# A change to a kernel

A Trainium2 kernel in raw Bass. Each change is traced through the code before it is run; then its result is given, and at the end why.

## The inputs

From the reference program:

~~~python
D_MODEL = 1024
BATCH = 1
SEQ = 512
DEPTH = 2
DEC_BATCH = 8
DEC_SEQ = 1
PAST_LEN = 1024
PAGE_SIZE = 128
N_EVEN = (DEPTH + 1) // 2
N_ODD = DEPTH // 2
POOL_WIDTH = D_MODEL // 2
POOL_GROUPS = 4
POOL_GROUP_DIM = POOL_WIDTH // POOL_GROUPS
POOL_WINDOWS = (2, 4, 8, 16)
POOL_STATE = max(POOL_WINDOWS) - 1
RET_HEADS = 4
RET_QK_DIM = 64
RET_V_DIM = (D_MODEL - POOL_WIDTH) // RET_HEADS
RET_CHUNK = 128
ROPE_BASE = 10000.0
RET_QK = RET_HEADS * RET_QK_DIM
RET_V = RET_HEADS * RET_V_DIM
AB_IN = POOL_WIDTH + 2 * RET_QK + 2 * RET_V
FOX_HEADS = 16
FOX_HEAD_DIM = D_MODEL // FOX_HEADS
FOX_BLOCK = 128
FOX_IN = 3 * D_MODEL + FOX_HEADS
N_MEM = 256
MEM_HEADS = 4
MEM_HEAD_DIM = D_MODEL // MEM_HEADS
N_GROUPS = 4
EXPERTS_PER_GROUP = 4
N_EXPERTS = N_GROUPS * EXPERTS_PER_GROUP
EXPERT_HIDDEN = D_MODEL // 4
TOP_K_FINE = 2
DEEPNORM_ALPHA = (2 * DEPTH) ** 0.25
DEEPNORM_BETA = (8 * DEPTH) ** -0.25
LN_EPS = 1e-5
kernel_name = 'hybrid_pool_retention_fox_hmoe_step'
~~~

The reference program's inputs, by name, type and shape:

~~~text
x_prompt: float32 [1, 512, 1024]
x_sample: float32 [8, 1, 1024]
mem_prompt: float32 [1, 256, 1024]
state_pool: float32 [1, 8, 15, 512]
state_ret: float32 [1, 8, 4, 64, 128]
cache_fox_k: float32 [1, 80, 128, 16, 64]
cache_fox_v: float32 [1, 80, 128, 16, 64]
cache_fox_logf: float32 [1, 80, 128, 16]
cache_mem_k: float32 [2, 8, 256, 4, 256]
cache_mem_v: float32 [2, 8, 256, 4, 256]
page_table: int32 [8, 8]
ln_g: float32 [2, 3, 1024]
ln_b: float32 [2, 3, 1024]
ab_w_in: float32 [1, 1024, 2048]
pool_w: float32 [1, 4, 128, 128]
pool_scale: float32 [1, 512]
ret_gn_g: float32 [1, 512]
ab_w_o: float32 [1, 1024, 1024]
fox_w_in: float32 [1, 1024, 3088]
fox_b_f: float32 [1, 16]
fox_w_o: float32 [1, 1024, 1024]
mem_wq: float32 [2, 1024, 1024]
mem_wkv: float32 [2, 1024, 2048]
mem_wo: float32 [2, 1024, 1024]
moe_w_gc: float32 [2, 1024, 4]
moe_b_gc: float32 [2, 4]
moe_w_gf: float32 [2, 4, 1024, 4]
moe_b_gf: float32 [2, 4, 4]
moe_w_up: float32 [2, 16, 1024, 256]
moe_w_gate: float32 [2, 16, 1024, 256]
moe_w_down: float32 [2, 16, 256, 1024]
~~~

## The kernel

This version passes the check below. Parts that the changes do not touch are left out, as marked.

~~~python
from contextlib import ExitStack
import numpy as np
import concourse.bass as bass
from concourse import mybir
P = 128
D = 1024
KT = D // P
SEQ = 512
NS = 8
T = SEQ + NS
HALF = T // 2
NCH = SEQ // P
NMEM = 256
NT = NCH + 1
# ... lines 15 to 36 left out
class Projections:
# ... lines 38 to 40 left out
        for name, tiles, kind in PHASES:
# ... lines 42 to 52 left out
    def groups(self, name):
        s = self.start[name]
        return [(g, m, h) for g, (nm, m, h) in enumerate(self.seq) if nm == name]
    def out(self, name, half=None, tiles=range(24)):
        a = v = 0
        for g, (nm, m, h) in enumerate(self.seq):
# ... lines 59 to 87 left out
def constants():
    c, at = [], {}
    def put(name, a):
        a = np.asarray(a, np.float32)
        full = np.zeros((P, a.shape[1]), np.float32)
        full[:a.shape[0]] = a
        at[name] = (sum(x.shape[1] for x in c), a.shape[1])
        c.append(full)
    i = np.arange(P)
    f = np.float32
    put("ident", np.eye(P))
    put("ones", np.ones((P, P)))
    put("meanD", np.full((P, P), 1.0 / D))
    put("meanH", np.full((P, P), 1.0 / P))
    put("causal", np.where(i[None, :] <= i[:, None], 0.0, MB))
    put("before", i[:, None] < i[None, :])
    rot = np.zeros((P, P))
    for o in range(P):
        rot[o + 32 if o % 64 < 32 else o - 32, o] = -1.0 if o % 64 < 32 else 1.0
    put("rot", rot)
    inv = f(10000.0) ** (-np.arange(32, dtype=f) / f(32))
    pos = np.concatenate([np.arange(SEQ), np.full(NS, 1024)]).astype(f)
    ang = inv[i % 32][:, None] * pos[None, :]
    put("cos", np.cos(ang.astype(f)))
    put("sin", np.sin(ang.astype(f)))
    lg = np.log(1.0 - 2.0 ** (-5.0 - np.arange(4)))
    dist = i[None, :] - i[:, None]
    put("decay", np.concatenate([np.where(dist >= 0, np.exp(lg[h] * np.maximum(dist, 0)), 0) / 8 for h in range(4)], 1))
    put("kdec", np.concatenate([np.repeat((np.exp(lg[h] * (127.0 - i)) / 8)[:, None], 64, 1) for h in range(4)], 1))
    hp = np.stack([lg[2 * q + (i >= 64)] for q in range(2)], 1)
    put("qdec", np.concatenate([np.exp(hp[:, q:q + 1] * (i + 1.0)[None, :]) for q in range(2)], 1))
    put("gam128", np.exp(hp * 128.0))
    put("gam1", np.exp(hp))
    win = np.zeros((120, 4 * NS))
    for g, w in enumerate((2, 4, 8, 16)):
        for b in range(NS):
            for t in range(15):
                win[15 * b + t, g * NS + b] = float(t >= 16 - w)
    put("win", win)
    rc = np.zeros((P, 64))
# ... lines 128 to 133 stand in the diff
    put("iota", np.repeat(i[None, :], P, 0))
    tok = np.zeros((P, NT))
    val = np.ones((P, NT))
    for t in range(NT):
        tok[:, t] = t * P + i
    tok[NS:, NCH] = 0
    val[NS:, NCH] = 0
    put("token", tok)
    put("valid", val)
    put("first", np.repeat(np.array([[4.0, 3.0, 2.0, 1.0]]), P, 0))
    put("eps", np.full((P, 1), EPS))
    put("one", np.full((P, 1), 1.0))
# ... lines 146 to 152 stand in the diff
        return nc.dram_tensor(name, shape, f32, kind="Internal").ap()
    x_rows = [scratch(f"x_rows{l}", [T, D]) for l in range(2)]
    y_rows = [scratch(f"y_rows{l}", [NBLK * P, D]) for l in range(2)]
    ctx = ExitStack()
    with ctx:
        def sb(name, shape, dt=f32):
            return ctx.enter_context(nc.sbuf_tensor(name, shape, dt))
        sems = {}
        def S(name):
            if name not in sems:
                sems[name] = ctx.enter_context(nc.semaphore(name))
            return sems[name]
        W = sb("W", [P, 8, 2048])
        X = sb("X", [P, KT, T])
        BIG = sb("BIG", [P, 2 * KT * T])
        O = sb("O", [P, KT, T])
        TMP = sb("TMP", [P, KT, T])
        TOK = sb("TOK", [P, NT * D])
        MKV = sb("MKV", [P, 4 * D])
# ... lines 172 to 178 stand in the diff
        SLOT = sb("SLOT", [P, 2 * NT], i32)
        PS = ctx.enter_context(nc.psum_tensor("PS", [P, 8 * 512], f32))
        def bank(i, n=1):
            return PS[:, i * 512:(i + n) * 512]
        def cst(name, rows=P):
            s, n = CONST_AT[name]
            return CS[0:rows, s:s + n]
        def view(t, start, *dims):
            n = int(np.prod(dims))
            flat = t[:, start:start + n]
            if len(dims) == 1:
                return flat
            names = "abcd"[:len(dims)]
            return flat.rearrange(f"p ({' '.join(names)}) -> p {' '.join(names)}", **dict(zip(names[1:], dims[1:])))
        def bc(ap, axis, n):
            return ap.unsqueeze(axis).to_broadcast(list(ap.shape[:axis]) + [n] + list(ap.shape[axis:]))
        TMPF = TMP[:, :, :].rearrange("p a b -> p (a b)")
        OF = O[:, :, :].rearrange("p a b -> p (a b)")
        HT_ = view(BIG, 0, 16, T)
        ident = cst("ident")
        ident16 = CS[0:16, CONST_AT["ident"][0]:CONST_AT["ident"][0] + 16]
        ones = cst("ones")
        U = view(TMPF, 0, 4, 536)
        ROPE_T = view(TMPF, 2144, 2, HALF)
        QDEC = view(TMPF, 2664, 2, SEQ)
        W1 = view(MKV, 0, 4, 536)
        W2 = view(MKV, 2144, 3, 536)
        DIFF = view(BIG, 12 * T, 4, T)
        K_TOK = view(TOK, 0, NCH, 256)
        V_TOK = view(TOK, 1024, NCH, 512)
        SC = view(TOK, 3072, 2, 512)
        KVS = view(TOK, 4096, 768)
        STATE_POOL = O[0:120, 4, 0:512]
        POOLW = view(W[:, 7, :], 0, 4, P)
        SR = view(W[:, 6, :], 0, 2, NS, P)
        KDIAG = view(MKV, 0, NS, 256)
        RO = O[:, 4:8, :]
        ST = view(EX, 0, 2, 2, P)
        HN = view(BIG, 12 * T, 2, 2, HALF)
        MEMT = view(TOK, 0, KT, NMEM)
        MK = view(MKV, 0, KT, NMEM)
        MV = view(MKV, 2048, 2, D)
        XG = view(BIG, 0, 2, D)
        XGT = view(BIG, 2048, 2, KT, P)
        HID = view(BIG, 4096, 2, 256)
        HIDT = view(BIG, 4608, 2, 2, P)
        YB = view(BIG, 5120, 2, D)
        YG = view(OF, 0, 2, 2, D)
        LNG, LNB = view(MKV, 0, D), view(MKV, D, D)
        XT = view(TOK, 0, NT, D)
        WG, BG = view(SM, 0, KT, 20), view(SM, 160, 20)
        WF = view(SM, 180, KT, 16)
        SQ = view(SM, 628, 8, 2)
# ... lines 232 to 240 stand in the diff
        MPT = view(BIG, KT * T + 512, 2, 2, SEQ)
        FP_ = view(EX, 0, 2, 512)
        FPT = view(MKV, 0, 2, NCH, SEQ)
        QBLK = view(TOK, 4 * D, NS, P)
        VROWS = TOK[0:NS, 4 * D:5 * D]
        CUM = view(OF, 0, 2, D)
        LGX = view(OF, 4 * T, 2, D)
        PTX = view(TMPF, 0, 2, PAGES, P)
        HEADS = view(TMPF, 2 * D, D)
        VNEW = view(TMPF, 3 * D, D)
        PM = view(TMPF, 0, 2, NMEM)
        PTM = view(TMPF, 512, 2, 2, P)
        HEADS_M = view(TMPF, D, D)
        def page_in(k, n):
            return S(f"page{k}"), 16 * (n + (4 if k % 2 == 0 else 0))
        def sample_in(l, j, n):
            return S(f"page{2 * j}"), 16 * (n + (4 + 2 * PAGES) * l)
        def page(n):
            return W[:, 4 + n // 2, n % 2 * D:(n % 2 + 1) * D]
        def sample(j):
            return W[:, 4 + j, :]
        Wl = [W[:, s, :].rearrange("p (k n) -> p k n", k=KT) for s in range(6)]
        Wd = [W[:, s, :].rearrange("p (k n) -> p k n", k=2) for s in range(6)]
        w_src = {"ab_in": a["ab_w_in"], "ab_o": a["ab_w_o"], "fox_in": a["fox_w_in"], "fox_o": a["fox_w_o"]}
        for l in range(2):
            w_src[f"kv{l}"], w_src[f"mq{l}"], w_src[f"mo{l}"] = a["mem_wkv"][l], a["mem_wq"][l], a["mem_wo"][l]
# ... lines 267 to 399 left out
        def _(pe):
            def mm(out, lhsT, rhs, start=True, stop=True, **kw):
                return nc.tensor.matmul(out, lhsT, rhs, start=start, stop=stop, **kw)
            def proj(name, src, ready, hooks={}, n=HALF):
                for pos, (g, m, h) in enumerate(PROJ.groups(name)):
# ... lines 405 to 409 left out
                    for k in range(KT):
                        if name in ("kv0", "kv1") and m >= 8:
                            last = mm(bank(g % 4)[:, 0:BW], src[:, k, (m % 2) * P:(m % 2 + 1) * P], w[:, k, :], k == 0, k == KT - 1)
                        else:
                            last = mm(bank(g % 4)[:, 0:n], w[:, k, (m % 2) * P:(m % 2 + 1) * P],
# ... lines 415 to 418 left out
            def transposes(name, i, parts):
# ... lines 420 to 423 left out
                for c0, src in parts:
                    k, m = src.shape[0], src.shape[1]
                    last = nc.tensor.transpose(bank(4 + n % 2)[0:m, c0:c0 + k], src, ident[0:k, 0:k])
                last.then_inc(S("tr_acc"), 1)
            def ln_mean(q, h):
                pe.wait_ge(S("ln_sum"), 2 * q + 1)
                mm(bank(6)[:, 0:HALF], cst("meanD"), XSUM).then_inc(S("ln_mean"), 1)
# ... lines 431 to 434 left out
            def ln_var(q, h):
# ... lines 436 to 438 left out
                mm(bank(7)[:, 0:HALF], cst("meanD"), XSUM).then_inc(S("ln_var"), 1)
# ... lines 440 to 457 left out
            for r in range(8):
                if r >= 2:
                    pe.wait_ge(S("rope_used"), r - 1)
                mm(bank(6 + r % 2)[:, 0:HALF], cst("rot"), HT_[:, r // 2, (r % 2) * HALF:(r % 2 + 1) * HALF]).then_inc(S("rope_acc"), 1)
# ... lines 462 to 470 left out
            for g in range(4):
                last = mm(bank(6)[:, g * NS:(g + 1) * NS], STATE_POOL[:, g * P:(g + 1) * P], cst("win", 120)[:, g * NS:(g + 1) * NS])
            last.then_inc(S("win_acc"), 1)
            pe.wait_ge(S("pool_diff"), 1)
            for u in range(8):
                if u >= 2:
                    pe.wait_ge(S("pool_out"), u - 1)
                mm(bank(6 + u % 2)[:, 0:HALF], POOLW[:, u // 2, :], DIFF[:, u // 2, (u % 2) * HALF:(u % 2 + 1) * HALF]).then_inc(S("pool_acc"), 1)
# ... lines 479 to 481 left out
            for c in range(NCH):
# ... lines 483 to 485 left out
                for h in (0, 2, 1, 3):
                    r = slice(64 * (h % 2), 64 * (h % 2) + 64)
                    last = mm(bank(6 - h % 2)[:, (h // 2) * P:(h // 2 + 1) * P], HT_[r, 2 + h // 2, cols], HT_[r, h // 2, cols])
# ... lines 489 to 491 left out
                for h in range(4):
                    r = slice(64 * (h % 2), 64 * (h % 2) + 64)
                    last = mm(bank(4)[r, (h // 2) * P:(h // 2 + 1) * P], K_TOK[:, c, h * 64:(h + 1) * 64], V_TOK[:, c, h * P:(h + 1) * P])
# ... lines 495 to 498 left out
                for h in (0, 2, 1, 3):
                    r = slice(64 * (h % 2), 64 * (h % 2) + 64)
                    o_ = bank(7 - 4 * (h % 2))[:, (h // 2) * P:(h // 2 + 1) * P]
                    last = mm(o_, V_TOK[:, c, h * P:(h + 1) * P], SC[:, c % 2, h * P:(h + 1) * P], True, c == 0)
                    if c >= 1:
                        last = mm(o_, ST[r, (c - 1) % 2, h // 2, :], QDEC[r, h // 2, cols], False, True)
# ... lines 505 to 508 left out
            for b in range(NS):
                for h in range(4):
                    r = slice(64 * (h % 2), 64 * (h % 2) + 64)
                    last = mm(bank(4 + b // 2)[r, (2 * (b % 2) + h // 2) * P:(2 * (b % 2) + h // 2 + 1) * P],
# ... lines 513 to 515 left out
            for h in (0, 2, 1, 3):
                for b in range(NS):
                    r = slice(64 * (h % 2), 64 * (h % 2) + 64)
                    last = mm(bank(3 - h % 2)[:, (h // 2) * NS + b:(h // 2) * NS + b + 1], SR[r, h // 2, b, :], HT_[r, h // 2, SEQ + b:SEQ + b + 1])
            last.then_inc(S("rs_o"), 1)
            pe.wait_ge(S("rs_o_out"), 2)
            for u in range(9):
                if u < 8:
                    if u >= 2:
                        pe.wait_ge(S("hn_cent"), u - 1)
                    mm(bank(4 + u % 2)[:, 0:HALF], cst("meanH"), RO[:, u // 2, (u % 2) * HALF:(u % 2 + 1) * HALF]).then_inc(S("hn_mean"), 1)
                if u >= 1:
# ... lines 528 to 531 left out
                    mm(bank(6 + v % 2)[:, 0:HALF], cst("meanH"), HN[:, v % 2, 0, :]).then_inc(S("hn_var"), 1)
# ... lines 533 to 537 left out
            for l in range(2):
                if l == 1:
# ... lines 540 to 543 left out
                    for h in range(2):
                        for k in range(KT):
                            last = mm(bank(6 + h)[0:16, 0:HALF], WF[:, k, :], X[:, k, h * HALF:(h + 1) * HALF], k == 0, k == KT - 1)
                        last.then_inc(S("f_acc"), 1)
                    def logf_rows():
                        pe.wait_ge(S("logf"), 1)
                        for t in range(NT):
                            w = P if t < NCH else NS
                            last = nc.tensor.transpose(bank(6)[0:w, t * 16:(t + 1) * 16], FZ[:, t * P:t * P + w], ident16)
                        last.then_inc(S("logf_rows"), 1)
                    def key_quad(i):
# ... lines 555 to 557 left out
                        if i == PAGES:
                            pe.wait_ge(S("logf_out"), 1)
                        for j in range(4):
                            pe.wait_ge(*page_in(i % 2 * 4 + j, i // 2 + 1))
                        for f in range(KT):
                            for j in range(4):
                                last = mm(bank(4 + 2 * s_ + c // 4)[32 * j:32 * j + 16, c % 4 * P:(c % 4 + 1) * P],
                                          QBLK[:, 4 * s_ + j, f * 16:(f + 1) * 16], page(i % 2 * 4 + j)[:, f * P:(f + 1) * P], f == 0, f == KT - 1)
                        last.then_inc(S("qk"), 1)
                    def new_logits():
                        wait_out(pe, "fox_in", None, range(16))
                        pe.wait_ge(S("qk_out"), 1)
                        for s_ in range(2):
                            for f in range(KT):
                                for j in range(4):
                                    b = 4 * s_ + j
                                    mm(bank(4)[32 * j:32 * j + 16, s_:s_ + 1], QBLK[:, b, f * 16:(f + 1) * 16], HT_[:, 8 + f, SEQ + b:SEQ + b + 1],
                                       f == 0, f == KT - 1)
                        for j in range(4):
                            last = mm(bank(4)[32 * j:32 * j + 16, 2:4], ident16[:, 0:16], FZ[:, SEQ + j:T:4])
                        last.then_inc(S("new_acc"), 1)
                    proj("fox_in", X, lambda m, h, pos: None, {5: logf_rows, 36: new_logits, **{17 + 2 * i: lambda i=i: key_quad(i) for i in range(16)}})
                    wait_out(pe, "fox_in")
                    pe.wait_ge(S("new_out"), 1)
                    pe.wait_ge(S("qk_out"), 2)
                    to_rows("fv", TMP, range(NCH))
# ... lines 584 to 590 stand in the diff
                        r = slice(64 * (h % 2), 64 * (h % 2) + 64)
                        n = (qt + 1) * P
                        if u >= 2:
# ... lines 594 to 601 stand in the diff
                        if u >= 2:
                            pe.wait_ge(S("fa_te"), u - 1)
                        for k in range(qt + 1):
                            last = nc.tensor.transpose(bank(4 + u % 2)[:, k * P:(k + 1) * P], FP_[:, u % 2, k * P:(k + 1) * P], ident)
                        last.then_inc(S("fa_t"), 1)
                    def values(h):
                        pe.wait_ge(S("fa_te"), 4 * h + 4)
                        if h >= 4:
                            pe.wait_ge(S("fa_out"), h - 3)
                        o_ = bank(h // 2 % 2)
                        r = slice(64 * (h % 2), 64 * (h % 2) + 64)
                        for k in range(NCH):
                            last = mm(o_[r, k * P:SEQ], TOK[:, k * D + h * 64:k * D + (h + 1) * 64], FPT[:, h % 2, k, k * P:SEQ], k == 0, k == NCH - 1)
                        last.then_inc(S("fa_o"), 1)
                    def flip_pages(g):
                        pe.wait_ge(S("fs_p"), 3)
                        if g >= 2:
                            pe.wait_ge(S("ptx"), g - 1)
                        for c in range(4):
                            last = nc.tensor.transpose(bank(2 + g % 2)[:, c * P:(c + 1) * P], LGX[:, g // 2, (g % 2 * 4 + c) * P:(g % 2 * 4 + c + 1) * P], ident)
                        last.then_inc(S("ptx_acc"), 1)
                    def value_quad(i):
                        s_, c = divmod(i, PAGES)
                        if i == 0:
                            pe.wait_ge(S("ptx"), 4)
                        if i == PAGES:
# ... lines 628 to 630 left out
                        for g in range(2):
                            for j in range(4):
                                last = mm(bank(2 + g)[32 * j:32 * j + 16, :], PTX[:, s_, c, 32 * j:32 * j + 16],
                                          page(i % 2 * 4 + j)[:, g * 512:(g + 1) * 512], c == 0, c == PAGES - 1)
                        last.then_inc(S("pv"), 1)
                    def collect(s_):
                        pe.wait_ge(S("heads"), s_ + 1)
                        for f in range(KT):
                            last = mm(bank(2)[:, f * 4:(f + 1) * 4], HEADS[:, f * P:(f + 1) * P], cst("member"))
# ... lines 640 to 665 left out
                def scores(u):
                    h, qt = u // 4, u % 4
                    if u >= 2:
                        pe.wait_ge(S("ma_p"), 16 * l + u - 1)
                    for j in range(2):
                        last = mm(bank(6 + u % 2)[:, 0:NMEM], HT_[:, 2 * h + j, qt * P:(qt + 1) * P], MK[:, 2 * h + j, :], j == 0, j == 1)
                    last.then_inc(S("ma_acc"), 1)
                def flip(u):
# ... lines 674 to 676 left out
                    for k in range(2):
                        last = nc.tensor.transpose(bank(4 + u % 2)[:, k * P:(k + 1) * P], MP[:, u % 2, k * P:(k + 1) * P], ident)
                    last.then_inc(S("ma_t"), 1)
                def values(h):
                    pe.wait_ge(S("ma_te"), 16 * l + 4 * h + 4)
                    for dt in range(2):
                        if h >= 1:
                            pe.wait_ge(S("ma_out"), 8 * l + 2 * (h - 1) + dt + 1)
                        for k in range(2):
                            last = mm(bank(dt), MV[:, k, (2 * h + dt) * P:(2 * h + dt + 1) * P], MPT[:, h % 2, k, :], k == 0, k == 1)
                        last.then_inc(S("ma_o"), 1)
                def sample_keys(s_):
# ... lines 689 to 692 left out
                    for c in range(KT):
                        for j in range(4):
                            last = mm(bank(2)[32 * j:32 * j + 4, s_ * NMEM:(s_ + 1) * NMEM], QM[:, 4 * s_ + j, c * 4:(c + 1) * 4],
                                      sample(j)[:, c * NMEM:(c + 1) * NMEM], c == 0, c == KT - 1)
                    last.then_inc(S("mqk"), 1)
                def flip_sample():
                    pe.wait_ge(S("ms_p"), 2 * (l + 1))
                    for s_ in range(2):
                        for c in range(2):
                            last = nc.tensor.transpose(bank(3)[:, (2 * s_ + c) * P:(2 * s_ + c + 1) * P], PM[:, s_, c * P:(c + 1) * P], ident)
                    last.then_inc(S("ptm_acc"), 1)
                def sample_values(s_):
# ... lines 705 to 709 left out
                    for c in range(2):
                        for g in range(2):
                            for j in range(4):
                                last = mm(bank(6 + g)[32 * j:32 * j + 4, :], PTM[:, s_, c, 32 * j:32 * j + 4],
                                          sample(j)[:, c * D + g * 512:c * D + (g + 1) * 512], c == 0, c == 1)
                    last.then_inc(S("mpv"), 1)
                def sample_collect(s_):
                    pe.wait_ge(S("heads_m"), 2 * l + s_ + 1)
                    for f in range(KT):
                        last = mm(bank(6)[:, f * 4:(f + 1) * 4], HEADS_M[:, f * P:(f + 1) * P], cst("member"))
# ... lines 720 to 739 left out
                def route(tiles):
                    for t in tiles:
                        w = P if t < NCH else NS
                        for k in range(KT):
                            last = mm(bank(0)[0:w, t * 20:(t + 1) * 20], X[:, k, t * P:t * P + w], WG[:, k, :], k == 0, k == KT - 1)
# ... lines 745 to 756 left out
                for t in range(NT):
                    for t2 in range(t + 1):
                        mm(bank(7)[:, t * 16:(t + 1) * 16], cst("before") if t2 == t else ones, M[:, t2, :], t2 == 0, t2 == t)
                for t in range(NT):
                    last = mm(bank(7)[:, 80:96], ones, M[:, t, :], t == 0, t == NT - 1)
# ... lines 762 to 764 left out
                for n in range(2 * NT):
                    last = mm(bank(6)[:, 0:NBLK], view(OF, 1024, 10, P)[:, n, :], view(OF, 2304, 10, NBLK)[:, n, :], n == 0, n == 2 * NT - 1)
# ... lines 767 to 769 left out
                def gather_in(j, q):
# ... lines 771 to 777 left out
                    for k in range(KT):
                        last = nc.tensor.transpose(bank(k // 4)[:, (k % 4) * P:(k % 4 + 1) * P], XG[:, q, k * P:(k + 1) * P], ident)
                        if k % 4 == 3:
                            last.then_inc(S("xt_acc"), 1)
                def gate_up(j, q):
# ... lines 783 to 789 left out
                    for k in range(KT):
                        last = mm(bank(2), XGT[:, q, k, :], gu[:, k, :], k == 0, k == KT - 1)
                    last.then_inc(S("gu_acc"), 1)
                def hidden(j, q):
# ... lines 794 to 796 left out
                    for k in range(2):
                        last = nc.tensor.transpose(bank(3)[:, k * P:(k + 1) * P], HID[:, q, k * P:(k + 1) * P], ident)
                    last.then_inc(S("ht_acc"), 1)
                def down(j, q):
# ... lines 801 to 805 left out
                    for n in range(2):
                        for k in range(2):
                            last = mm(bank(4 + n), HIDT[:, q, k, :], Wd[3 * q + 2][:, k, n * 512:(n + 1) * 512], k == 0, k == 1)
# ... lines 809 to 830 left out
        def _(dve):
            V = nc.vector
            steps = [0]
            def link(ins):
                steps[0] += 1
                ins.then_inc(S("dve_step"), 1)
                dve.wait_ge(S("dve_step"), steps[0])
            def evac(name, put, hooks={}):
                for pos, (g, m, h) in enumerate(PROJ.groups(name)):
                    if evac_engine(name, m, h) == "V":
                        dve.wait_ge(S("proj_acc"), g + 1)
                        put(m, h, bank(g % 4)).then_inc(S("proj_V"), 1)
# ... lines 843 to 847 left out
            def ln_cent(q, h, name):
# ... lines 849 to 854 left out
                V.tensor_tensor(x, x, bc(bank(6)[:, 0:HALF], 1, KT), ALU.subtract).then_inc(S("ln_cent"), 1)
# ... lines 856 to 866 left out
            def softmax(pre, u, base, src, n, scale):
                dve.wait_ge(S(pre + "_acc"), base + u + 1)
                link(V.tensor_reduce(STAT[:, 0, u:u + 1], src[:, 0:n], AX.X, ALU.max))
                V.tensor_scalar(STAT[:, 1, u:u + 1], STAT[:, 0, u:u + 1], -scale, None, ALU.mult).then_inc(S(pre + "_nm"), 1)
            def softmax_sum(pre, u, base):
                dve.wait_ge(S(pre + "_p"), base + u + 1)
                V.reciprocal(STAT[:, 3, u:u + 1], STAT[:, 2, u:u + 1]).then_inc(S(pre + "_rz"), 1)
            MX, BB, LNEW, NBIAS, DN, Z, PNEW, RZ = [SQ[:, k, :] for k in range(8)]
            PN = MX
            def clear_queries():
                link(V.memset(QBLK, 0.0))
            def spread_queries():
                wait_out(dve, "fox_in", None, range(8))
                for n in range(2):
                    r = slice(64 * n, 64 * n + 64)
                    last = V.tensor_copy(QBLK[r, :, n:P:18], HT_[r, 0:8, SEQ:T].rearrange("p f b -> p b f"))
                    if n == 0:
                        link(last)
                last.then_inc(S("qblk"), 1)
            def forget_abs():
                dve.wait_ge(S("fz"), 2)
                V.scalar_tensor_tensor(FA, FZ, -1.0, FZ, ALU.mult, ALU.max).then_inc(S("f_abs"), 1)
            def forget_log():
                dve.wait_ge(S("f_ln"), 2)
                V.scalar_tensor_tensor(FZ, FZ, 0.0, FA, ALU.min, ALU.subtract).then_inc(S("logf"), 1)
# ... lines 892 to 898 stand in the diff
            def past_logits(n):
                s_, g = divmod(n, 2)
                dve.wait_ge(S("qk"), 4 * (n + 1))
                V.scalar_tensor_tensor(LGX[:, s_, g * 512:(g + 1) * 512], bank(4 + n), 0.125, CUM[:, s_, g * 512:(g + 1) * 512],
                                       ALU.mult, ALU.subtract).then_inc(S("qk_out"), 1)
            def new_logits():
                dve.wait_ge(S("new_acc"), 1)
                V.tensor_tensor(BB, CUM[:, :, D - 1], bank(4)[:, 2:4], ALU.add)
                V.tensor_scalar(LNEW, bank(4)[:, 0:2], 0.125, None, ALU.mult).then_inc(S("new_out"), 1)
            def past_max():
                dve.wait_ge(S("qk_out"), 4)
                dve.wait_ge(S("new_out"), 1)
                link(V.tensor_reduce(MX, LGX, AX.X, ALU.max))
                link(V.tensor_tensor(MX, MX, BB, ALU.add))
                link(V.tensor_tensor(MX, MX, LNEW, ALU.max))
                V.tensor_tensor(NBIAS, BB, MX, ALU.subtract)
                V.tensor_tensor(DN, LNEW, MX, ALU.subtract).then_inc(S("fs_nb"), 1)
            def past_norm():
                dve.wait_ge(S("fs_p"), 3)
                link(V.tensor_tensor(Z, Z, PNEW, ALU.add))
                link(V.reciprocal(RZ, Z))
                link(V.tensor_tensor(PN, PNEW, RZ, ALU.mult))
            def new_values(s_):
                dve.wait_ge(S("ld_vn"), 64 * (s_ + 1))
                link(V.tensor_scalar(VNEW, VNEW, PN[:, s_:s_ + 1], None, ALU.mult))
            def pick(s_):
# ... lines 925 to 927 left out
                V.tensor_tensor(heads, heads, bc(cst("pick16"), 2, 64), ALU.mult).then_inc(S("heads"), 1)
            def put_sample(acc, s_):
                V.tensor_copy(O[:, :, SEQ + 4 * s_:SEQ + 4 * s_ + 4], acc[:, 0:32].rearrange("p (f j) -> p f j", f=KT)).then_inc(S("sa_out"), 1)
            def out_fox(s_):
                dve.wait_ge(S("coll"), s_ + 1)
                put_sample(bank(2), s_)
            def spread_queries_m(l):
                wait_out(dve, f"mq{l}")
                V.tensor_copy(QM[:, :, 0:32:9], HT_[:, 0:8:2, SEQ:T].rearrange("p f b -> p b f"))
                V.tensor_copy(QM[:, :, 4:32:9], HT_[:, 1:8:2, SEQ:T].rearrange("p f b -> p b f")).then_inc(S("qm"), 1)
            def max_m(l):
                dve.wait_ge(S("mqk"), 2 * l + 2)
                link(V.tensor_reduce(MX, bank(2).rearrange("p (s m) -> p s m", s=2), AX.X, ALU.max))
                V.tensor_scalar(NBIAS, MX, -1.0 / 16.0, None, ALU.mult).then_inc(S("ms_nm"), 1)
            def norm_m(l):
                dve.wait_ge(S("ms_p"), 2 * (l + 1))
                link(V.reciprocal(RZ, Z))
            def pick_m(l, s_):
                dve.wait_ge(S("mpv"), 2 * l + s_ + 1)
                V.scalar_tensor_tensor(HEADS_M.rearrange("p (h d) -> p h d", h=4), bank(6, 2).rearrange("p (h d) -> p h d", h=4), RZ[:, s_:s_ + 1],
                                       bc(cst("pick4"), 2, D // 4), ALU.mult, ALU.mult).then_inc(S("heads_m"), 1)
            def out_m(l, s_):
                dve.wait_ge(S("coll_m"), 2 * l + s_ + 1)
                put_sample(bank(6), s_)
            V.memset(bank(0, 8), 0.0).then_inc(S("ps_zero"), 1)
            link(V.memset(QM, 0.0))
            V.memset(U[:, :, 0:16], 0.0).then_inc(S("u_pad"), 1)
            def put_abin(m, h, src):
                dst = U[:, m, 16 + h * HALF:16 + (h + 1) * HALF] if m < 4 else HT_[:, m - 4, h * HALF:(h + 1) * HALF]
# ... lines 957 to 962 stand in the diff
                dve.wait_ge(S("rope_acc"), r + 1)
                wait_out(dve, "ab_in")
                V.tensor_tensor(ROPE_T[:, r % 2, :], bank(6 + r % 2)[:, 0:HALF], cst("sin")[:, hc], ALU.mult).then_inc(S("rope_used"), 1)
                link(V.tensor_tensor(x, x, cst("cos")[:, hc], ALU.mult))
                dve.wait_ge(S("rope_used"), r + 1)
                V.tensor_tensor(x, x, ROPE_T[:, r % 2, :], ALU.add).then_inc(S("rope_out"), 1)
            for c in range(NCH):
                g = TR.start["ab_k"] + c
                dve.wait_ge(S("tr_acc"), g + 1)
                V.tensor_tensor(K_TOK[:, c, :], bank(4 + g % 2)[:, 0:256], cst("kdec"), ALU.mult).then_inc(S("tr_V"), 1)
            dve.wait_ge(S("rope_out"), 8)
            for q in range(2):
                last = V.tensor_tensor(QDEC[:, q, :].rearrange("p (c i) -> p c i", c=NCH), HT_[:, q, 0:SEQ].rearrange("p (c i) -> p c i", c=NCH),
                                       bc(cst("qdec")[:, q * P:(q + 1) * P], 1, NCH), ALU.mult)
            last.then_inc(S("ret_qdec"), 1)
            dve.wait_ge(S("u_pad"), 1)
            e_ = 16 + SEQ
            link(V.tensor_tensor(W1[:, :, 1:e_], U[:, :, 1:e_], U[:, :, 0:e_ - 1], ALU.add))
            link(V.tensor_tensor(W2[:, :, 3:e_], W1[:, 1:4, 3:e_], W1[:, 1:4, 1:e_ - 2], ALU.add))
            link(V.tensor_tensor(W1[:, 2:4, 7:e_], W2[:, 1:3, 7:e_], W2[:, 1:3, 3:e_ - 4], ALU.add))
            link(V.tensor_tensor(W2[:, 2, 15:e_], W1[:, 3, 15:e_], W1[:, 3, 7:e_ - 8], ALU.add))
            dve.wait_ge(S("win_acc"), 1)
            sums = [W1[:, 0], W2[:, 0], W1[:, 2], W2[:, 2]]
            for g in range(4):
                w = 2 ** (g + 1)
                V.scalar_tensor_tensor(DIFF[:, g, 16:SEQ], sums[g][:, 32:e_], 1.0 / w, U[:, g, 32:e_], ALU.mult, ALU.subtract)
                link(V.tensor_tensor(DIFF[:, g, 0:16], sums[g][:, 16:32], cst("rcount")[:, 16 * g:16 * g + 16], ALU.mult))
                V.tensor_tensor(DIFF[:, g, 0:16], DIFF[:, g, 0:16], U[:, g, 16:32], ALU.subtract)
                link(V.tensor_tensor(DIFF[:, g, SEQ:T], bank(6)[:, g * NS:(g + 1) * NS], U[:, g, e_:16 + T], ALU.add))
                last = V.scalar_tensor_tensor(DIFF[:, g, SEQ:T], DIFF[:, g, SEQ:T], 1.0 / w, U[:, g, e_:16 + T], ALU.mult, ALU.subtract)
            last.then_inc(S("pool_diff"), 1)
            wait_tr(dve, "ab_s")
            V.tensor_tensor(KDIAG[0:NS], bc(KVS[0:NS, 0:256], 1, NS), bc(ident[0:NS, 0:NS], 2, 256), ALU.mult).then_inc(S("kdiag"), 1)
            for c in range(NCH):
                dve.wait_ge(S("ret_sc"), c + 1)
                for odd in range(2):
                    V.tensor_tensor(SC[:, c % 2, :].rearrange("p (a b i) -> p a b i", a=2, b=2)[:, :, odd, :],
                                    bank(6 - odd)[:, 0:256].rearrange("p (a i) -> p a i", a=2),
                                    cst("decay").rearrange("p (a b i) -> p a b i", a=2, b=2)[:, :, odd, :], ALU.mult).then_inc(S("ret_p"), 1)
# ... lines 1002 to 1004 left out
                for q in range(2):
                    if c == 0:
                        ins = V.tensor_copy(ST[:, 0, q, :], bank(4)[:, q * P:(q + 1) * P])
                    else:
                        ins = V.scalar_tensor_tensor(ST[:, c % 2, q, :], ST[:, (c - 1) % 2, q, :], cst("gam128")[:, q:q + 1],
# ... lines 1010 to 1013 left out
            for bp in range(4):
                for q in range(2):
                    V.scalar_tensor_tensor(SR[:, q, 2 * bp:2 * bp + 2, :], SR[:, q, 2 * bp:2 * bp + 2, :], cst("gam1")[:, q:q + 1],
# ... lines 1017 to 1019 left out
            for u in range(9):
                if u < 8:
                    x = RO[:, u // 2, (u % 2) * HALF:(u % 2 + 1) * HALF]
                    dve.wait_ge(S("hn_mean"), u + 1)
                    V.tensor_tensor(x, x, bank(4 + u % 2)[:, 0:HALF], ALU.subtract).then_inc(S("hn_cent"), 1)
# ... lines 1025 to 1036 left out
            for l in range(2):
# ... lines 1038 to 1093 left out
                first = cst("first")
# ... lines 1095 to 1107 left out
                V.tensor_tensor(CE, C4, bc(CM, 2, 4), ALU.subtract).then_inc(S("r_ce"), 1)
# ... lines 1109 to 1115 left out
                V.tensor_tensor(F2, F2, F1, ALU.subtract).then_inc(S("r_f2"), 1)
                link(V.tensor_tensor(G1, G1, bc(cst("valid"), 2, 4), ALU.mult))
# ... lines 1118 to 1126 left out
                link(V.tensor_tensor_scan(INC, ones[:, 0:16], NB, 0.0, ALU.mult, ALU.add))
                link(V.tensor_tensor(START, INC, NB, ALU.subtract))
                link(V.tensor_tensor(CMP, bc(INC, 1, NBLK), bc(cst("iota")[:, 0:NBLK], 2, 16), ALU.is_le))
# ... lines 1130 to 1137 left out
                for n, (e_m, v_) in enumerate(((E1, HI), (E1, LO), (E2, HI), (E2, LO))):
                    link(V.tensor_tensor(HJ, e_m, v_, ALU.mult))
                    link(V.tensor_reduce(HL[:, n, :], HJ, AX.X, ALU.add))
                for c in range(2):
                    link(V.scalar_tensor_tensor(SF[:, c, :], HL[:, 2 * c, :], float(P), HL[:, 2 * c + 1, :], ALU.mult, ALU.add))
                    V.tensor_copy(SLOT[:, c * NT:(c + 1) * NT], SF[:, c, :])
                    for t in range(NT):
                        V.tensor_scalar(OL[:, c * NT + t, :], cst("iota"), HL[:, 2 * c + 1, t:t + 1], None, ALU.is_equal)
                        last = V.tensor_scalar(OH[:, c * NT + t, :], cst("iota")[:, 0:NBLK], HL[:, 2 * c, t:t + 1], cst("token")[:, t:t + 1],
# ... lines 1147 to 1154 left out
                link(V.reciprocal(GATE[:, 0, :], CSUM))
                V.tensor_tensor(GATE[:, 1, :], GATE[:, 0, :], F2, ALU.mult).then_inc(S("gates"), 1)
# ... lines 1157 to 1185 left out
                for t in range(NT):
                    w = P if t < NCH else NS
                    z, y1, y2 = XT[0:w, t, :], YG[0:w, t % 2, 0, :], YG[0:w, t % 2, 1, :]
                    st, mv = SM[0:w, 628 + 16 * t:640 + 16 * t], SM[0:w, 720 + 4 * t:722 + 4 * t]
                    dve.wait_ge(S("y_scaled"), NT * l + t + 1)
                    link(V.scalar_tensor_tensor(y1, y2, GATE[0:w, 1, t:t + 1], y1, ALU.mult, ALU.add))
# ... lines 1192 to 1196 left out
                    rs = SM[0:w, 722 + 4 * t:723 + 4 * t]
                    link(V.reciprocal(rs, rs))
                    dve.wait_ge(S("z_mv"), NT * l + t + 1)
                    last = V.tensor_scalar(z, z, mv[:, 0:1], rs, ALU.subtract, ALU.mult)
# ... lines 1201 to 1207 left out
        def _(act):
# ... lines 1209 to 1213 left out
            def evac(name, put, hooks={}):
                for pos, (g, m, h) in enumerate(PROJ.groups(name)):
                    if evac_engine(name, m, h) == "A":
                        act.wait_ge(S("proj_acc"), g + 1)
                        put(m, h, bank(g % 4)).then_inc(S("proj_A"), 1)
                    if pos in hooks:
                        hooks[pos]()
            def tr(name, i, put):
                g = TR.start[name] + i
                act.wait_ge(S("tr_acc"), g + 1)
                put(bank(4 + g % 2)).then_inc(S("tr_A"), 1)
# ... lines 1225 to 1227 left out
            def ln_finish(q, h, between=None):
# ... lines 1229 to 1231 left out
                A.activation(SD, bank(7)[:, 0:HALF], ACT.Sqrt, bias=cst("eps")).then_inc(S("ln_sd"), 1)
# ... lines 1233 to 1250 left out
            act.dma_start(SM[:, 180:308], a["fox_w_f"]).then_inc(S("ld_prm"), 16)
            act.dma_start(BF, a["fox_b_f"]).then_inc(S("ld_prm"), 16)
            def router(l):
                act.dma_start(SM[:, 0:180], a["router"][l]).then_inc(S("ld_router"), 16)
# ... lines 1255 to 1283 left out
            for u in range(8):
# ... lines 1285 to 1291 left out
                A.activation(HN[:, u % 2, 1, :], bank(6 + u % 2)[:, 0:HALF], ACT.Sqrt, bias=cst("eps")).then_inc(S("hn_sd"), 1)
# ... lines 1293 to 1296 left out
            for l in range(2):
                qi = 4 * l
                if l == 1:
                    p2 = 2 * KT
                    for f in range(KT):
                        tr("z", f, lambda src: A.activation(X[:, f, 0:SEQ], src, ACT.Identity, scale=PRM[:, p2 + f:p2 + f + 1],
                                                            bias=PRM[:, 48 + p2 + f:49 + p2 + f]))
                    def put_z(src):
                        for f in range(KT):
                            last = A.activation(X[:, f, SEQ:T], src[:, f * NS:(f + 1) * NS], ACT.Identity, scale=PRM[:, p2 + f:p2 + f + 1],
                                                bias=PRM[:, 48 + p2 + f:49 + p2 + f])
                        return last
                    tr("z", KT, put_z)
                    act.wait_ge(S("ld_prm"), 64)
                    for h in range(2):
                        act.wait_ge(S("f_acc"), h + 1)
                        A.activation(FZ[:, h * HALF:(h + 1) * HALF], bank(6 + h)[0:16, 0:HALF], ACT.Identity, bias=BF).then_inc(S("fz"), 1)
                    def forget_exp():
                        act.wait_ge(S("f_abs"), 1)
                        A.activation(FA, FA, ACT.Exp, scale=-1.0).then_inc(S("f_ln"), 1)
                        act.wait_ge(S("f_ln"), 1)
                        A.activation(FA, FA, ACT.Ln, bias=cst("one")[0:16, :]).then_inc(S("f_ln"), 1)
                    def forget_rows():
                        act.wait_ge(S("logf_rows"), 1)
                        copy(LROW[:, 0:NCH, :], bank(6)[:, 0:64].rearrange("p (t h) -> p t h", t=NCH))
                        copy(LROW[0:NS, NCH, :], bank(6)[0:NS, 64:80]).then_inc(S("logf_out"), 1)
                        act.wait_ge(S("logf_out"), 1)
                        store(o["logf"][0:SEQ].rearrange("(t p) h -> p t h", p=P), LROW[:, 0:NCH, :], "st_logf")
# ... lines 1325 to 1330 stand in the diff
                        for g in range(2):
                            tr("fv", 2 * t + g, lambda src: copy(TOK[:, t * D + g * 512:t * D + (g + 1) * 512], src))
                    wait_tr(act, "fv")
                    store(o["fox_v"].rearrange("(t p) n -> p t n", p=P), TOK[:, 0:4 * D].rearrange("p (t n) -> p t n", t=NCH), "st_fv")
                    for g in range(2):
                        tr("fvs", g, lambda src: copy(VROWS[:, g * 512:(g + 1) * 512], src[0:NS, :]))
                    wait_tr(act, "fvs")
                    store(o["fox_v_sample"], VROWS, "st_fvs")
                    def past_exp(s_):
                        act.wait_ge(S("fs_nb"), 1)
                        A.activation(LGX[:, s_, :], LGX[:, s_, :], ACT.Exp, bias=SQ[:, 3, s_:s_ + 1], accum_out=SQ[:, 5, s_:s_ + 1]).then_inc(S("fs_p"), 1)
                    def new_exp():
                        act.wait_ge(S("fs_nb"), 1)
                        A.activation(SQ[:, 6, :], SQ[:, 4, :], ACT.Exp).then_inc(S("fs_p"), 1)
                    def put_flipped(g):
                        act.wait_ge(S("ptx_acc"), g + 1)
                        copy(PTX[:, g // 2, (g % 2) * 4:(g % 2) * 4 + 4, :], bank(2 + g % 2).rearrange("p (c r) -> p c r", c=4)).then_inc(S("ptx"), 1)
                    sample_steps = {1: lambda: past_exp(0), 2: lambda: past_exp(1), 3: new_exp, 6: lambda: put_flipped(0), 7: lambda: put_flipped(1),
                                    9: lambda: put_flipped(2), 10: lambda: put_flipped(3)}
                    for u in range(66):
                        if u < 64:
                            n = (u % 4 + 1) * P
                            act.wait_ge(S("fa_nm"), u + 1)
                            if u >= 2:
                                act.wait_ge(S("fa_t"), u - 1)
                            A.activation(FP_[:, u % 2, 0:n], bank(6 + u % 2)[:, 0:n], ACT.Exp, scale=0.125, bias=STAT[:, 1, u:u + 1],
# ... lines 1357 to 1362 left out
                        if u >= 2:
                            v = u - 2
                            h, qt = v // 4, v % 4
                            act.wait_ge(S("fa_t"), v + 1)
                            if qt == 0 and h >= 2:
                                act.wait_ge(S("fa_o"), h - 1)
                            copy(FPT[:, h % 2, 0:qt + 1, qt * P:(qt + 1) * P],
                                 bank(4 + v % 2)[:, 0:(qt + 1) * P].rearrange("p (k i) -> p k i", k=qt + 1)).then_inc(S("fa_te"), 1)
# ... lines 1371 to 1392 left out
                for u in range(18):
# ... lines 1394 to 1403 left out
                    if u >= 2:
                        v = u - 2
                        h, qt = v // 4, v % 4
                        act.wait_ge(S("ma_t"), 16 * l + v + 1)
                        if qt == 0 and h >= 2:
                            act.wait_ge(S("ma_o"), 8 * l + 2 * (h - 1))
                        copy(MPT[:, h % 2, :, qt * P:(qt + 1) * P], bank(4 + v % 2)[:, 0:256].rearrange("p (k i) -> p k i", k=2)).then_inc(S("ma_te"), 1)
# ... lines 1411 to 1479 left out
                for t in range(NT):
# ... lines 1481 to 1483 left out
                    A.activation(y1, y1, ACT.Copy, scale=GATE[0:w, 0, t:t + 1]).then_inc(S("y_scaled"), 1)
                    act.wait_ge(S("z_mv"), NT * l + t + 1)
                    A.activation(SM[0:w, 722 + 4 * t:723 + 4 * t], SM[0:w, 721 + 4 * t:722 + 4 * t], ACT.Sqrt, bias=cst("eps")[0:w, :]).then_inc(S("z_sd"), 1)
# ... lines 1487 to 1495 left out
        def _(pool):
            G = nc.gpsimd
            for l in range(2):
                if l == 1:
# ... lines 1500 to 1509 left out
                    for s_ in range(2):
                        if s_ == 1:
                            pool.wait_ge(S("heads"), 1)
                        for j in range(4):
                            pool.dma_start(VNEW[32 * j:32 * j + 32, :], o["fox_v_sample"][4 * s_ + j:4 * s_ + j + 1, :].to_broadcast([32, D])).then_inc(S("ld_vn"), 16)
# ... lines 1515 to 1521 left out
                if l == 1:
                    for k, src in ((0, a["ln_g"]), (1, a["ln_b"])):
                        pool.dma_start(view(MKV, k * D, D), src[1, 2:3, :].to_broadcast([P, D])).then_inc(S("ld_ln"), 16)
# ... lines 1525 to 1577 left out
def kernel(**inputs):
# ... lines 1579 to 1587 left out
    aps["const"] = nc.dram_tensor("tables", CONST.shape, mybir.dt.float32, kind="ExternalInput").ap()
    outs = {name: nc.dram_tensor(f"out_{name}", shape, mybir.dt.float32, kind="ExternalOutput").ap() for name, shape in OUTPUTS.items()}
    build(nc, aps, outs)
    r = run(nc, [arrays], core_ids=[0])
    return tuple(np.ascontiguousarray(y) for y in layout_outputs({name: r.results[0][f"out_{name}"] for name in OUTPUTS}))
~~~

## The check

Each version is built for the chip and then run in the instruction-level simulator with its race detector on. The run must end, and the outputs must be finite and agree with the reference within bounds. A version can fail by a data race, a semaphore race, a deadlock, NaN or inf, wrong values, a read of memory that it has not written, or a refusal by the build. The simulator fills memory that was never written with NaN and refuses most reads of bytes that still belong to an earlier tile.

## Change 1, to the kernel above

~~~diff
--- before.py
+++ after.py
@@ -128,6 +128,7 @@
     for g, w in enumerate((2, 4, 8, 16)):
         rc[:, 16 * g:16 * g + 16] = 1.0 / np.minimum(w, np.arange(16) + 1.0)
     put("rcount", rc)
+    put("stack3", np.kron(np.ones((3, 1)), np.eye(16)))
     put("pick16", np.kron(np.ones((4, 1)), np.eye(32)[:, :16]))
     put("pick4", np.kron(np.ones((4, 1)), np.eye(32)[:, :4]))
     put("member", np.kron(np.eye(4), np.ones((32, 1))))
@@ -146,7 +147,7 @@
     return np.concatenate(c, 1), at
 CONST, CONST_AT = constants()
 def build(nc, a, o):
-    f32, i32, u32 = mybir.dt.float32, mybir.dt.int32, mybir.dt.uint32
+    f32, bf16, i32, u32 = mybir.dt.float32, mybir.dt.bfloat16, mybir.dt.int32, mybir.dt.uint32
     ALU, ACT, AX = mybir.AluOpType, mybir.ActivationFunctionType, mybir.AxisListType
     RED = bass.bass_isa.ReduceOp
     def scratch(name, shape):
@@ -172,7 +173,8 @@
         CS = sb("CS", [P, CONST.shape[1]])
         PRM = sb("PRM", [P, 104])
         EX = sb("EX", [P, 1040])
-        SM = sb("SM", [P, 1920])
+        SM = sb("SM", [P, 1104])
+        BT = sb("BT", [P, 1808], bf16)
         PT = sb("PT", [1, 64], i32)
         EB = sb("EB", [1, NBLK], i32)
         IDX = sb("IDX", [P, NBLK], i32)
@@ -232,9 +234,11 @@
         QM = view(SM, 756, NS, 32)
         LROW = view(SM, 1012, NT, 16)
         STAT = view(SM, 372, 4, 64)
-        NC8 = SM[0:16, 1396:1396 + SEQ]
-        BF = SM[0:16, 1908:1909]
-        GATE = view(SM, 1909, 2, NT)
+        BF = SM[0:16, 1092:1093]
+        GATE = view(SM, 1093, 2, NT)
+        IDENT_B, CAUSAL_B, SEL_B = BT[:, 0:P], BT[:, P:2 * P], BT[0:48, 2 * P:2 * P + 16]
+        C3 = BT[0:48, 272:272 + SEQ]
+        C_MID, C_LOW = BT[0:16, 784:784 + SEQ], BT[0:16, 1296:1296 + SEQ]
         SD, RS, XSUM = EX[:, 0:HALF], EX[:, HALF:2 * HALF], EX[:, 2 * HALF:3 * HALF]
         FZ, FA = EX[0:16, 0:T], EX[0:16, T:2 * T]
         MP = view(BIG, KT * T, 2, 256)
@@ -584,7 +588,8 @@
                     for g in range(2):
                         transposes("fvs", g, [(f * P, TMP[:, 4 * g + f, SEQ:T]) for f in range(4)])
                     pe.wait_ge(S("qk_out"), 4)
-                    pe.wait_ge(S("nc8"), 1)
+                    pe.wait_ge(S("c_parts"), 1)
+                    pe.wait_ge(S("ld_c3"), 32)
                     U_ = [(h, qt) for h in range(16) for qt in range(NCH)]
                     def scores(u):
                         h, qt = U_[u]
@@ -594,8 +599,8 @@
                             pe.wait_ge(S("fa_p"), u - 1)
                         b = bank(6 + u % 2)
                         mm(b[:, 0:n], HT_[r, h // 2, qt * P:(qt + 1) * P], HT_[r, 8 + h // 2, 0:n], True, False)
-                        mm(b[:, 0:n], ident16[:, h:h + 1].to_broadcast([16, P]), NC8[:, 0:n], False, False)
-                        mm(b[:, qt * P:n], ident, cst("causal"), False, True).then_inc(S("fa_acc"), 1)
+                        mm(b[:, 0:n], SEL_B[:, h:h + 1].to_broadcast([48, P]), C3[:, 0:n], False, False)
+                        mm(b[:, qt * P:n], IDENT_B, CAUSAL_B, False, True).then_inc(S("fa_acc"), 1)
                     def flip(u):
                         h, qt = U_[u]
                         pe.wait_ge(S("fa_pn"), u + 1)
@@ -892,7 +897,13 @@
             def forget_sums():
                 dve.wait_ge(S("logf"), 1)
                 link(V.tensor_tensor_scan(FA[:, 0:SEQ], cst("ones")[0:16, 0:1].to_broadcast([16, SEQ]), FZ[:, 0:SEQ], 0.0, ALU.mult, ALU.add))
-                V.tensor_scalar(NC8, FA[:, 0:SEQ], -8.0, None, ALU.mult).then_inc(S("nc8"), 1)
+                link(V.tensor_scalar(FA[:, 0:SEQ], FA[:, 0:SEQ], -8.0, None, ALU.mult))
+                for n, part in enumerate((C3[0:16, :], C_MID, C_LOW)):
+                    last = V.tensor_copy(part, FA[:, 0:SEQ])
+                    if n < 2:
+                        link(last)
+                        link(V.tensor_tensor(FA[:, 0:SEQ], FA[:, 0:SEQ], part, ALU.subtract))
+                last.then_inc(S("c_parts"), 1)
             def past_sums(s_):
                 dve.wait_ge(S("ld_lf"), 16 * NS * PAGES)
                 link(V.tensor_tensor_scan(CUM[:, s_, :], ones[:, 0:1].to_broadcast([P, D]), LGX[:, s_, :], 0.0, ALU.mult, ALU.add))
@@ -957,6 +968,9 @@
                 return V.tensor_copy(dst, src[:, 0:HALF])
             evac("ab_in", put_abin)
             dve.wait_ge(S("ld_const"), 16)
+            V.tensor_copy(IDENT_B, ident)
+            V.tensor_copy(CAUSAL_B, cst("causal"))
+            V.tensor_copy(SEL_B, cst("stack3", 48))
             for r in range(8):
                 hc = slice((r % 2) * HALF, (r % 2 + 1) * HALF)
                 x = HT_[:, r // 2, hc]
@@ -1325,6 +1339,9 @@
                         store(o["logf"][SEQ:T], LROW[0:NS, NCH, :], "st_logf")
                     evac("fox_in", lambda m, h, src: copy(HT_[:, m, h * HALF:(h + 1) * HALF] if m < 16 else TMP[:, m - 16, h * HALF:(h + 1) * HALF],
                                                           src[:, 0:HALF]), {2: forget_exp, 7: forget_rows})
+                    act.wait_ge(S("c_parts"), 1)
+                    act.dma_start(C3[16:32, :], C_MID).then_inc(S("ld_c3"), 16)
+                    act.dma_start(C3[32:48, :], C_LOW).then_inc(S("ld_c3"), 16)
                     wait_out(act, "fox_in")
                     store(o["fox_k"], HT_[:, 8:16, :], "st_fk")
                     for t in range(NCH):
~~~

### Trace

1. Diff, hunk by hunk.
 - `put("stack3", ...)`: 48×16 table, adding 16 columns to CONST and CS.
 - `bf16` is named.
 - `SM` shrinks from 1920 to 1104 fp32 columns, and `BT`, [128, 1808] bf16, is added.
 - `NC8` goes. `BF` moves to column 1092 and `GATE` to 1093. Views IDENT_B, CAUSAL_B, SEL_B, C3, C_MID and C_LOW are cut from BT.
 - PE waits for `c_parts` ≥ 1 and `ld_c3` ≥ 32 instead of `nc8`.
 - `scores`: second and third matmuls become bf16, the second with K = 48. Banks 6 and 7 as before.
 - `forget_sums`: scales FA in place and splits it into three bf16 parts.
 - DVE fills IDENT_B, CAUSAL_B and SEL_B after `ld_const`.
 - ACT waits for `c_parts` and issues two DMAs into C3[16:48].

2. The table. `np.kron(np.ones((3, 1)), np.eye(16))` is 48 rows by 16 columns, and row 16a+i holds 1 at column i. `put` pads it to 128 rows and takes the offset before appending. Later tables shift by 16, and the printed lookups go through `CONST_AT`; `ident` lies ahead of it. `aps["const"]` takes `CONST.shape`. The table is consistent.

3. Space. CONST has 896 columns through `rot`, 1040 for cos and sin, 512 + 256 + 256, then 2 + 2 + 32 + 64 + 16 + 16 + 4 + 4, then 128 + 5 + 5 + 4 + 1 + 1. That is 3244 columns, 12976 bytes. Per partition:
 - W 65536, X 16640, BIG 33280, O 16640, TMP 16640, TOK 20480, MKV 16384: 185600 bytes.
 - CS 12976, PRM 416, EX 4160, SM 4416, BT 3616, PT 256, SLOT 40: 25880 bytes.
 - EB and IDX are 4·NBLK each. NBLK is left out, but at a few tens it costs a few hundred bytes.

 The total is 211480 plus EB and IDX. The Trainium skill puts trn2's usable SBUF at about 208 KiB, or 212992 bytes. About 1.5 KB remains for EB and IDX. The change itself adds 3616 + 64 − 3264 = 416 bytes.

4. Do the SM views fit in 1104 columns? QM is 756..1012, LROW is 1012..1092, BF is 1092, and GATE has 2·5 = 10 columns at 1093..1103. STAT is 372..628, SQ is 628..644, and the norm columns reach 722 + 16 + 1 = 739. None overlaps the moved BF or GATE. Router scratch views are partly in left-out lines, so whether one uses columns past 1092 cannot be read; the printed ones fit. `BF` is loaded under the same name by `act.dma_start(BF, ...)`.

5. BT cuts: 0..128, 128..256, 256..272, 272..784, 784..1296, 1296..1808. Nothing overlaps and the last ends exactly at 1808.

6. The split, by hand. FA holds the prefix sum after the linked scan. The linked multiply scales it by −8.
 - n = 0: copy to C3[0:16] in bf16, linked; FA −= part, linked.
 - n = 1: copy to C_MID, linked; FA −= part, linked.
 - n = 2: copy to C_LOW with `c_parts` +1.

 Every same-engine read-after-write has a `link` between, which the Trainium skill says is needed because the pipeline drain does not make it safe. The two SBUF inputs of the subtract, FA and part, both start at partition 0, so they share a quadrant. Three bf16 parts of about 8 bits each carry roughly fp32 precision, so the bias does not lose meaningful accuracy. Each copy is a cast and not an accumulation into low precision.

7. Does anything later need the unsplit FA? Its columns are EX 520..1040, and FP_ overlays EX 0..1024. ACT writes FP_ after `fa_nm`, which follows `fa_acc`, which follows PE's `c_parts` wait. FA's last reader, the C_LOW copy, is therefore finished.

8. Partition movement. C3[16:32] starts at partition 16, and compute engines write only C3[0:16], C_MID and C_LOW, all at partition 0. The two ACT DMAs move bf16 to bf16, with no cast, so HWDGE is allowed. ACT waits for `c_parts` first. C_MID's own copy was waited for through `dve_step` before the C_LOW copy was issued, so `c_parts` covers both sources. Each DMA adds 16, and PE waits for 32, the full count of both, so partial increments cannot satisfy it. Rows 0–15 come under `c_parts`. All 48 rows of C3 are written before the first read.

9. Are the bf16 constants written before PE reads them? `V.tensor_copy(IDENT_B, ident)` and its two neighbours follow `dve.wait_ge(S("ld_const"), 16)`. They carry no semaphore of their own. DVE is a strict FIFO, and PE reads them only after `c_parts`, raised by a much later DVE instruction that itself followed many linked waits. The neighbouring rope ops touch HT_ and TMP, not BT. The order holds.

10. Matmul legality. `SEL_B[:, h:h+1].to_broadcast([48, P])` is bf16 with K = 48; `C3[:, 0:n]` is bf16 on partitions 0–47, so both operands start at 0. The result for every output row is C3[h] + C3[16+h] + C3[32+h]. N is at most 512, one bank. The group opens with the fp32 score matmul, `start` True over columns 0:n; the next two add in fp32 PSUM. The third covers qt·128..n, 128 columns, matching CAUSAL_B's width.

11. Could the bf16 mask become infinite, so that 0·inf gives NaN? CAUSAL_B rounds `MB`, whose value is in a left-out line. bf16 has fp32's exponent range, so only a value within rounding of −FLT_MAX would overflow. Nothing printed indicates such a value. IDENT_B is exact.

12. Deadlock: does DVE's `forget_sums` need something ACT does after its new wait? It waits for `logf`, which needs `f_ln` 2 from ACT's hook at position 2, inside the earlier evac. ACT's wait stands after that evac, ahead of the fv transposes. The line that places the `forget_sums` call is left out. In the printed functions, the DVE waits for ACT's later work include `fs_p` and the softmax waits, and softmax itself lies behind the PE wait that `nc8` used to hold. PE stalls at most on `tr_A` for fv until ACT resumes, and `c_parts` does not depend on PE's fv work in any printed line. The DMA is issued by ACT before fv, so PE's `ld_c3` wait is met.

13. Semaphore reuse: `c_parts` and `ld_c3` are raised only in the layer-1 path, once and twice, and never cleared.

14. Weighing. No certain fault follows from the printed lines. The riskiest access is PE's read of C3[16:48]; it is closed by `pe.wait_ge(S("ld_c3"), 32)` behind ACT's `c_parts` wait. The remaining risk is hidden SM scratch past column 1104, the MB value, and the unseen call site of `forget_sums`. A pass is forecast.

Verdict before the run: it passes the check (chance of passing: 83 in 100).

### Result

The version failed with a data race.

~~~text
PsumBankConflict: PSUM bank conflict (core 0): PE WRITE(PS) and the earlier PE WRITE(PS) both use PSUM bank 6, partitions 0-31, and nothing orders them: the earlier instruction is PE instruction #2881 and engine PE is only synchronized with PE instructions through #2875. PSUM collision: two Tensor Engine matmuls from different row tiles (stationary operands at SBUF partitions 64 and 0, tiling mode 64x128) write the same PSUM bank quadrant (partitions 0-127 and 0-127) without ordering. The PE array runs different row tiles of one tiling mode concurrently; on trn2 this is NRT error 1004 (PSUM_COLLISION) at 4 or more fp32 columns per matmul and silently wrong sums at 1-2 columns.
Prior Instruction I-5411 :  PE Matmult wait:S[fa_p]>=3 out=[dt.float32@PS_set+3072:[[4096, 128], [1, 128]]] in=[dt.float32@BIG_set+536640:[[8320, 64], [1, 128]], dt.float32@BIG_set+532480:[[8320, 64], [1, 128]]] start_tensor_calc=True stop_tensor_calc=False tile_size=(64, 128) tile_position=(64, 0) 
Current Instruction I-5412 :  PE Matmult out=[dt.float32@PS_set+3072:[[4096, 128], [1, 128]]] in=[dt.bfloat16@BT_set+272:[[1808, 48], [1, 128]], dt.bfloat16@BT_set+257:[[1808, 48], [0, 128]]] start_tensor_calc=False stop_tensor_calc=False tile_size=(64, 128) tile_position=(0, 0) 
~~~

## Trying a fix

The message names two adjacent writes to PSUM bank 6. I-5411 waits for `fa_p` >= 3, so `u` is 4, `h` is 1 and `qt` is 0: the score matmul reads partitions 64 to 127, tile (64, 128) at (64, 0). I-5412 is the new bias matmul: its K of 48 also gives mode 64x128, but at (0, 0). Different row tiles of one mode run concurrently, and queue order does not separate them. The same happens for every odd `h`, in banks 6 and 7. The old bias had K = 16; stacking three parts in `SEL_B` and `C3` set the fault off. A repair must take the bias out of that mode. Zero-padding both operands to 128 rows keeps one bf16 matmul; a second copy at partition 64 would need more transfers.

~~~diff
--- before.py
+++ after.py
@@ -237,6 +237,6 @@
         BF = SM[0:16, 1092:1093]
         GATE = view(SM, 1093, 2, NT)
-        IDENT_B, CAUSAL_B, SEL_B = BT[:, 0:P], BT[:, P:2 * P], BT[0:48, 2 * P:2 * P + 16]
-        C3 = BT[0:48, 272:272 + SEQ]
+        IDENT_B, CAUSAL_B, SEL_B = BT[:, 0:P], BT[:, P:2 * P], BT[:, 2 * P:2 * P + 16]
+        C3 = BT[:, 272:272 + SEQ]
         C_MID, C_LOW = BT[0:16, 784:784 + SEQ], BT[0:16, 1296:1296 + SEQ]
         SD, RS, XSUM = EX[:, 0:HALF], EX[:, HALF:2 * HALF], EX[:, 2 * HALF:3 * HALF]
@@ -600,5 +600,5 @@
                         b = bank(6 + u % 2)
                         mm(b[:, 0:n], HT_[r, h // 2, qt * P:(qt + 1) * P], HT_[r, 8 + h // 2, 0:n], True, False)
-                        mm(b[:, 0:n], SEL_B[:, h:h + 1].to_broadcast([48, P]), C3[:, 0:n], False, False)
+                        mm(b[:, 0:n], SEL_B[:, h:h + 1].to_broadcast([P, P]), C3[:, 0:n], False, False)
                         mm(b[:, qt * P:n], IDENT_B, CAUSAL_B, False, True).then_inc(S("fa_acc"), 1)
                     def flip(u):
@@ -971,5 +971,6 @@
             V.tensor_copy(IDENT_B, ident)
             V.tensor_copy(CAUSAL_B, cst("causal"))
-            V.tensor_copy(SEL_B, cst("stack3", 48))
+            V.tensor_copy(SEL_B, cst("stack3"))
+            link(V.memset(C3, 0.0))
             for r in range(8):
                 hc = slice((r % 2) * HALF, (r % 2 + 1) * HALF)
~~~

With K = 128 the bias spans all rows, so it is no longer another row tile of mode 64x128. The retention loop already mixes K = 64 and K = 128 writes in one bank. `put` pads `stack3` with zeros, and the linked memset clears `C3` before the split and both DMAs, so the extra rows add zero. BT keeps its size. A hidden second fault, perhaps in precision or left-out SM views, remains the main risk; a pass is likely. Chance of passing: 86 in 100.

The patched version passed the check.

The pass confirms that a K = 128 bias beside the 64-row score matmul raises no conflict in the simulator; the patched version was not run on a chip. The patch cures the fault and keeps the bf16 split, giving up only the 48-row operands. No run tested the linking of the `C3` memset alone. The cause's "must take the bias out of that mode" is too strong: its own copy at partition 64 would stay in it.

## Why change 1 failed

The deciding rule is in the message and the Trainium skill's PSUM page: two row tiles of one tiling mode may not write one bank × quadrant unordered. The old bias had K = 16, so it likely ran in a 32-row mode and did not share one with the K = 64 score matmul. A chip would be harmed: the skill measured error 1004 at 4 or more columns, and here there are 128 or more.

The trace in hindsight. Step 10 went wrong. It found the matmul legal because "both operands start at 0", looking at the bias matmul alone. It never compared the row tile of the score matmul, whose `r` starts at 64 for odd h, with that of the new K = 48.

The printed code pointed at it: retention issues heads as `for h in (0, 2, 1, 3)` into `bank(6 - h % 2)`, which keeps the two 64-row halves in separate banks. Working h = 1 by hand, beside the h = 0 case where both operands start at 0, would have raised the question.

Step 14 then named the read of C3[16:48] as riskiest; its semaphores do close it. Its "No certain fault follows from the printed lines" is false, since the printed `scores` shows both operands' rows. Its list of remaining risks leaves out the row tiles, so its forecast of a pass falls with step 10. Step 9 leans on "strict FIFO", which is not completion by itself; the `c_parts` increment on a much later DVE compute instruction, which it also cites, is what carries the argument. The byte sums of step 3 recount correctly.

To carry over. When a change alters a matmul's K or start partition, work out the row tile and tiling mode of every matmul that writes the same bank and quadrant with no wait between, in the same accumulation group or not, and for odd as well as even heads.
